# A change to a kernel

A Trainium2 kernel in Tile. Each change is traced through the code before it is run; then its result is given, and at the end why.

## The inputs

From the reference program:

~~~python
D_MODEL = 1024
BATCH = 1
SEQ = 512
DEPTH = 2
CHUNK = 64
N_A_LAYERS = max(1, DEPTH // 2)
N_B_LAYERS = DEPTH - N_A_LAYERS
A_HEADS = 16
A_HEAD_DIM = D_MODEL // A_HEADS
A_LEFT_CHUNKS = 8
A_BAND = (A_LEFT_CHUNKS + 1) * CHUNK
A_MAX_REL = 2 * CHUNK
B_HEADS = 16
B_NOPE_DIM = 64
B_ROPE_DIM = 32
B_V_DIM = 64
B_Q_LORA = 384
B_KV_LORA = 256
ROPE_THETA = 10000.0
Q_BLOCK = 128
FFN_DIM = 2816
CONV_WIDTH = 3
NORM_EPS = 1e-6
NEG_INF = -1e30
DEPTH_2 = 1
EPS = 1e-6
DA_HEADS = 8
DA_HEAD_DIM = 64
DA_WIDTH = DA_HEADS * 2 * DA_HEAD_DIM
ML_HEADS = 4
ML_WIDTH = D_MODEL
ML_HEAD_DIM = ML_WIDTH // ML_HEADS
CONV_WIDTH_2 = 4
D_FF = 2816
FFN_RES = 0.5
N_MOD = 9
_drawn_inputs = setup_inputs
def setup_inputs(seed=0):
    out = dict(first_inputs(seed))
    for name, value in second_inputs(seed + 1).items():
        if name != "x":
            out[name + "_2"] = value
    return out
def setup_inputs(seed=0):
    import zlib
    import numpy as np
    out = dict(_drawn_inputs(seed))
    spreads = {}
    factors = {'norm1_g': 8.0,
     'norm2_g': 5.805,
     'kv_mod_b': 8.0,
     'kv_norm_g': 8.0,
     'b_kv_lat_norm_g': 8.0,
     'b_q_norm_g': 8.0,
     'f_conv_b': 6.303,
     'final_g': 2.865,
     'lambda_q1_2': 45.939,
     'lambda_k1_2': 64.0,
     'lambda_q2_2': 14.592,
     'g_subln_2': 50.846,
     'conv_b_2': 8.0,
     'ml_skip_2': 95.714,
     'g_mlnorm_2': 79.021,
     'g_ff2_2': 11.09,
     'g_ff1_2': 5.992}
    for name, (base, spread) in spreads.items():
        noise = np.random.default_rng([zlib.crc32(name.encode()), seed]).standard_normal(out[name].shape)
        drawn = base * np.exp(spread * noise) if base else spread * noise
        out[name] = __import__('jax').numpy.asarray(drawn.astype(out[name].dtype))
    for name, factor in factors.items():
        out[name] = (out[name] * factor).astype(out[name].dtype)
    return out
~~~

## The kernel

This version passes the check below. Parts that the changes do not touch are left out, as marked.

~~~python
import math
from contextlib import ExitStack
import numpy as np
import concourse.bass as bass
import concourse.tile as tile
from concourse import mybir
from concourse.masks import make_identity
from concourse._compat import with_exitstack
F32 = mybir.dt.float32
F32R = mybir.dt.float32r
I32 = mybir.dt.int32
AF = mybir.ActivationFunctionType
ALU = mybir.AluOpType
PSUM = bass.MemoryType.PSUM
T = 512
P = 128
D = 1024
KD = 8
FF = 2816
KF = 22
CH = 64
NCH = T // CH
EPS = 1e-6
NEG = -1e30
BIG = 3.0e38
PARTS = [(0, 8), (8, 16), (16, 20)]
TAIL = 2
_COLS = [
# ... lines 29 to 36 left out
_OFF = {}
# ... lines 38 to 41 left out
NPAR = _n
def _blocks(w):
    k, n = w.shape
    return np.ascontiguousarray(
        w.reshape(k // P, P, n // P, P).transpose(2, 1, 0, 3).reshape(n // P, P, k)
    )
def _group(b, g):
    n, p, k = b.shape
    return np.ascontiguousarray(b.reshape(n // g, g, p, k).transpose(0, 2, 1, 3).reshape(n // g, p, g * k))
def _slab(w, cols, kts):
    k, n = w.shape
    a = w.reshape(k // P // kts, kts, P, n // cols, cols).transpose(3, 0, 2, 1, 4)
    return np.ascontiguousarray(a.reshape(n // cols, k // P // kts, P, kts * cols))
def _tail(w):
    return _group(_blocks(w[-TAIL * P:]), 4)
def _rows(w, k0, k1, g):
    return _group(_blocks(w[k0 * P:k1 * P]), g)
def _down(o, name, w):
    o[name + "0"] = _rows(w, 0, 8, 1)
    o[name + "1"] = _rows(w, 8, 16, 1)
    o[name + "2"] = _rows(w, 16, 20, 2)
    o[name + "t"] = _tail(w)
def _consts():
# ... lines 65 to 78 left out
    scanm = np.ascontiguousarray(np.stack([
        np.tile(np.where(first, 0.0, 1.0), (4, 1)), np.tile(np.where(first, NEG, 0.0), (4, 1)),
# ... lines 81 to 83 left out
    pl = np.zeros((4, 7, P), np.float32)
# ... lines 85 to 98 left out
def layout(i):
# ... lines 100 to 130 left out
    o["wkr"] = _blocks(np.tile(i["b_wkr"], (1, 4)))
# ... lines 132 to 159 left out
FULL = slice(0, T)
HALVES = (slice(0, T // 2), slice(T // 2, T))
class _Norm:
    def __init__(self, k, gs, sh):
        self.k, self.gs, self.sh = k, gs, sh
        self.accs = [k.tmp(tag="acc", bufs=3) for _ in range(2)]
        self.r, self.t = k.norm_tmps()
        self.u = [k.hl(k.gp, "u", 16) for _ in range(KD)]
    def stat(self, j, cs, fast=False):
        k = self.k
        if fast:
            ins = k.sq(self.accs[1], j, k.h[j], cs, first=j == 0)
        else:
            ins = k.sq(self.accs[j // 4], j, k.h[j], cs, eng=None if j // 4 else k.nc.gpsimd, first=j % 4 == 0)
        if j == 0 and cs.start == 0:
            k.lnexp(ins)
    def sums(self, cs):
        return self.k.colsum([(a, self.k.ones) for a in self.accs], cs)
    def apply(self, cs):
        k = self.k
        k.rsqrt(self.r, self.sums(cs), D, cs, self.t)
        self.write(cs)
    def write(self, cs):
        for j in range(KD):
            self.one(j, self.gs, cs)
    def one(self, j, gs, cs):
        k = self.k
        k.norm_mod(k.h[j], self.r, gs[:, j:j + 1], self.sh[:, j:j + 1], *self.u[j], cs,
                   k.nc.gpsimd if j % 2 else k.nc.vector)
class _Norm2(_Norm):
    def __init__(self, k, g, gs, sh):
        super().__init__(k, gs, sh)
        self.g = g
        self.gg = k.gp.tile([P, 8], F32, tag="gs", bufs=3, name="gg")
        k.nc.vector.tensor_tensor(self.gg, g, gs, ALU.mult)
        self.accs2 = [self.accs.pop(), k.tmp(tag="acc", bufs=3)]
        self.r1 = k.tmp(tag="rr", bufs=2)
    def stat(self, j, cs):
        k = self.k
        ins = k.sq(self.accs[0], j, k.h[j], cs, first=j == 0)
        if j == 0 and cs.start == 0:
            k.lnexp(ins)
        k.sq(self.accs2[j // 4], j, k.h[j], cs, self.g[:, j:j + 1], eng=None if j // 4 else k.nc.gpsimd,
             first=j % 4 == 0)
    def apply(self, cs):
        k, nc = self.k, self.k.nc
        ps = k.colsum([(a, k.epsones) for a in self.accs] + [(a, k.ones) for a in self.accs2], cs)
        k.rsqrt(self.r, ps, D, cs, self.t, eps=(k.eps2, EPS * EPS))
        for j in range(KD):
            self.one(j, self.gg, cs)
    def finish(self):
        k, nc = self.k, self.k.nc
        for cs in HALVES:
            k.rsqrt(self.r1, self.sums(cs), D, cs, self.t)
        for j in range(KD):
            h = k.h[j]
            nc.vector.scalar_tensor_tensor(h, h, self.g[:, j:j + 1], self.r1, ALU.mult, ALU.mult)
class _NormOut(_Norm):
    def __init__(self, k, g):
        self.k, self.g = k, g
        self.accs = [k.tmp(tag="acc", bufs=3) for _ in range(2)]
        self.r, self.t = k.norm_tmps()
    def write(self, cs):
        k, nc = self.k, self.k.nc
        for j in range(KD):
            h = k.h[j][:, cs]
            nc.vector.scalar_tensor_tensor(h, h, self.g[:, j:j + 1], self.r[:, cs], ALU.mult, ALU.mult)
            nc.sync.dma_start(k.out[j][:, cs], h)
class _K:
    def __init__(self, ctx, tc, a, out, dbg=None):
        self.tc, self.nc, self.a, self.out = tc, tc.nc, a, out
        self.dbg = dbg
        pool = lambda name, **k: ctx.enter_context(tc.tile_pool(name=name, bufs=1, **k))
        self.gp = pool("gp")
        self.ps = pool("ps", space=PSUM)
        self.dp = pool("dp", space=bass.MemoryType.DRAM)
        self.bg = []
    def col(self, name, j=0, n=1):
        return self.par[:, _OFF[name] + j: _OFF[name] + j + n]
    def tmp(self, shape=(P, T), dt=F32, tag="tmp", bufs=6):
        return self.gp.tile(list(shape), dt, tag=tag, bufs=bufs, name=tag)
    def pg(self, n=T, tag="g"):
        return self.ps.tile([P, n], F32, tag=tag, bufs={"g": 3, "s": 2, "t": 2, "o": 1}[tag], name="ps_" + tag)
    def wload(self, ap, n=1024):
        nc = self.nc
        r = self.gp.tile([P, 1024], F32, tag="wr", bufs=4, name="wr")
        nc.sync.dma_start(r[:, :n], ap)
        h = self.gp.tile([P, 1024], F32R, tag="wh", bufs=3, name="wh")
        l = self.gp.tile([P, 1024], F32R, tag="wl", bufs=3, name="wl")
        nc.scalar.copy(h[:, :n], r[:, :n])
        nc.vector.tensor_tensor(l[:, :n], r[:, :n], h[:, :n].bitcast(F32), ALU.subtract)
        return h, l
    def mm3(self, ps, wh, wl, xh, xl, start, stop):
        mm = self.nc.tensor.matmul
        mm(ps, wh, xh, start=start, stop=False)
        mm(ps, wh, xl, start=False, stop=False)
        mm(ps, wl, xh, start=False, stop=stop)
    def gemm(self, w, acts, off=0, tag="g"):
        ps = self.pg(tag=tag)
        n = len(acts)
        for k, (xh, xl) in enumerate(acts):
            s = slice(off + k * P, off + k * P + P)
            self.mm3(ps, w[0][:, s], w[1][:, s], xh, xl, k == 0, k == n - 1)
        return ps
    def split(self, src, h, l):
        self.nc.scalar.copy(h, src)
        self.nc.vector.tensor_tensor(l, src, h.bitcast(F32), ALU.subtract)
    def hl(self, pool, tag, bufs, src=None):
        h = pool.tile([P, T], F32R, tag=tag, bufs=bufs, name=tag + "h")
        l = pool.tile([P, T], F32R, tag=tag, bufs=bufs, name=tag + "l")
        if src is not None:
            self.split(src, h, l)
        return h, l
    def run_bg(self, n):
        for _ in range(min(n, len(self.bg))):
            self.bg.pop(0)()
    def sq(self, acc, j, src, cs=FULL, scale=1.0, eng=None, first=False):
        nc = self.nc
        if first:
            return nc.scalar.activation(acc[:, cs], src[:, cs], AF.Square, scale=scale)
        s = self.tmp(tag="sq", bufs=2)
        ins = nc.scalar.activation(s[:, cs], src[:, cs], AF.Square, scale=scale)
        (eng or nc.vector).tensor_tensor(acc[:, cs], acc[:, cs], s[:, cs], ALU.add)
        return ins
    def colsum(self, accs, cs=FULL, tag="s"):
        ps = self.pg(tag=tag)[:, :cs.stop - cs.start]
        for n, (acc, w) in enumerate(accs):
            self.nc.tensor.matmul(ps, w, acc[:, cs], start=n == 0, stop=n == len(accs) - 1)
        return ps
    def lnexp(self, ins):
        with self.tc.issue_after(ins.ins):
            self.preload = self.nc.scalar.preload_act_table_set("natural_log_exp_and_others")
    def rsqrt(self, r, ms, dim, cs, tmp, eps=None):
        nc = self.nc
        r, t = r[:, cs], tmp[:, cs]
        with self.tc.issue_after(self.preload.ins):
            nc.scalar.activation(r, ms, AF.Ln, bias=eps[0] if eps else self.eps, scale=1.0 / dim)
            nc.scalar.activation(r, r, AF.Exp, scale=-0.5)
        nc.vector.scalar_tensor_tensor(t, r, -0.5 / dim, r, ALU.mult, ALU.mult)
        nc.vector.scalar_tensor_tensor(t, ms, (eps[1] if eps else EPS) * dim, t, ALU.add, ALU.mult)
        nc.vector.scalar_tensor_tensor(r, t, 1.5, r, ALU.add, ALU.mult)
    def norm_tmps(self):
        return self.tmp(tag="rr", bufs=2), self.tmp(tag="nt", bufs=1)
    def norm_mod(self, src, r, gs, sh, h, l, cs=FULL, eng=None):
        nc = self.nc
        eng = eng or nc.vector
        t = self.tmp(tag="tn", bufs=2)[:, cs]
        nc.vector.scalar_tensor_tensor(t, src[:, cs], gs, r[:, cs], ALU.mult, ALU.mult)
# ... lines 308 to 330 left out
    def tail_weights(self, pool, tag, wname):
        nc = self.nc
        w = pool.tile([P, 4, 1024], F32R, tag=tag, name="tw")
        for q in range(2):
            r = self.gp.tile([P, 1024], F32, tag="wr", bufs=4, name="wr")
            nc.sync.dma_start(r, self.a[wname][q])
            self.split(r, w[:, q], w[:, 2 + q])
        return w
    def tail(self, tw, acts, gate, norm):
        for cs in HALVES:
            for j in range(8):
                ps = self.pg(tag="gsgtgstg"[j])[:, :T // 2]
                q, off = j // 4, (j % 4) * TAIL * P
                for k in range(TAIL):
                    s = slice(off + k * P, off + k * P + P)
                    self.mm3(ps, tw[:, q, s], tw[:, 2 + q, s], acts[k][0][:, cs], acts[k][1][:, cs],
                             k == 0, k == TAIL - 1)
                self.resid(j, ps, gate[:, j:j + 1], cs)
                norm.stat(j, cs)
            norm.apply(cs)
    def resid(self, j, ps, g, cs=FULL):
        self.nc.vector.scalar_tensor_tensor(self.h[j][:, cs], ps, g, self.h[j][:, cs], ALU.mult, ALU.add)
    def gemm_halves(self, ws, acts):
        pss = [self.pg() for _ in ws]
        for cs in HALVES:
            for w, ps in zip(ws, pss):
                for k, (xh, xl) in enumerate(acts):
                    s = slice(k * P, k * P + P)
                    self.mm3(ps[:, cs], w[0][:, s], w[1][:, s], xh[:, cs], xl[:, cs], k == 0, k == len(acts) - 1)
        return pss
    def gemv(self, j, cact, bias):
        nc = self.nc
        w = self.gp.tile([P, D], F32, tag="wr", bufs=4, name="wr")
        nc.sync.dma_start(w, self.a["mod"][j])
        nc.vector.tensor_tensor_reduce(w, w, cact, 1.0, 0.0, ALU.mult, ALU.add, accum_out=self.mods[:, j:j + 1])
        nc.vector.tensor_tensor(self.mods[:, j:j + 1], self.mods[:, j:j + 1], bias, ALU.add)
    def gain_scale(self, sc, g):
        nc = self.nc
        o = self.gp.tile([P, 8], F32, tag="gs", bufs=3, name="gs")
        nc.vector.scalar_tensor_tensor(o, sc, 1.0, g, ALU.add, ALU.mult)
        return o
    def softmax(self, pool, s, n, add, scale, pn):
        nc = self.nc
        st = self.gp.tile([P, 4], F32, tag="st", bufs=12, name="st")
        p = pool.tile([P, T], F32, tag="p", bufs=pn, name="p")
        nc.vector.tensor_tensor_reduce(p[:, :n], s[:, :n], add, -scale, BIG, ALU.add, ALU.min, accum_out=st[:, 0:1])
        nc.scalar.activation(p[:, :n], p[:, :n], AF.Exp, bias=st[:, 0:1], scale=-1.0, accum_out=st[:, 1:2])
        nc.vector.reciprocal(st[:, 2:3], st[:, 1:2])
        return p, st
    def head(self, pool, probs, v, m):
        nc = self.nc
        pth = pool.tile([P, 13, P], F32R, tag="pth", bufs=2, name="pth")
        ptl = pool.tile([P, 13, P], F32R, tag="ptl", bufs=2, name="ptl")
        for i in range(4):
            p = probs(i)
            t = self.pg(tag="t")
            for j in range(i + 1):
                nc.tensor.transpose(t[:, j * P:(j + 1) * P], p[:, j * P:(j + 1) * P], self.ident)
            sl = slice(i, 4 * i + 1, 3)
            self.split(t[:, :P * (i + 1)].rearrange("p (j q) -> p j q", q=P), pth[:, sl, :], ptl[:, sl, :])
        ps = self.pg(tag="o")
        o = ps[:m, :]
        for j in range(4):
# ... lines 394 to 396 left out
    def vsplit(self, pool, src):
        h = pool.tile([P, 4, P], F32R, tag="vs", bufs=4, name="vsh")
        l = pool.tile([P, 4, P], F32R, tag="vs", bufs=4, name="vsl")
        self.split(src, h, l)
        return h, l
    def pair_out(self, pool, dram, p, ps, e):
        if e == 0:
            self.o32 = pool.tile([P, T], F32, tag="o", bufs=2, name="o")
        self.nc.scalar.copy(self.o32[64 * e:64 * e + 64], ps[0:64, :])
        if e == 1 and p < 7:
            self.nc.sync.dma_start(dram[p], self.o32)
    def pairs_back(self, dram):
        oo = []
        for p in range(8):
            if p < 7:
                t = self.tmp(tag="tn", bufs=2)
                self.nc.sync.dma_start(t, dram[p])
            else:
                t = self.o32
            oo.append(self.hl(self.gp, "u", 16, t))
        return oo
    def build(self):
        nc, a, gp = self.nc, self.a, self.gp
        self.ones = gp.tile([P, P], F32, tag="ones", name="ones")
        nc.gpsimd.memset(self.ones, 1.0)
        self.onesr = gp.tile([P, P], F32R, tag="onesr", name="onesr")
        nc.vector.tensor_copy(self.onesr, self.ones)
        self.ident = gp.tile([P, P], F32, tag="ident", name="ident")
        make_identity(nc, self.ident)
        self.eps = gp.tile([P, 1], F32, tag="eps", name="eps")
        nc.gpsimd.memset(self.eps, EPS)
        self.eps2 = gp.tile([P, 1], F32, tag="eps2", name="eps2")
        nc.gpsimd.memset(self.eps2, EPS * EPS)
        self.epsones = gp.tile([P, P], F32, tag="epsones", name="epsones")
        nc.gpsimd.memset(self.epsones, EPS)
        self.par = gp.tile([P, NPAR], F32, tag="par", name="par")
        self.mods = gp.tile([P, 184], F32, tag="mods", name="mods")
        self.mask = gp.tile([P, T], F32, tag="mask", name="mask")
        nc.gpsimd.memset(self.mask, 0.0)
        nc.gpsimd.memset(self.mask[0:64, 448:512], NEG)
        self.h = [gp.tile([P, T], F32, tag=f"h{k}", name=f"h{k}") for k in range(KD)]
        with self.tc.tile_pool(name="ca", bufs=1) as ca:
            cact = self.c_act(ca, 0)
            nc.sync.dma_start(self.par[:, :56], a["par"][:, :56])
            for k in range(KD):
                nc.sync.dma_start(self.h[k][:, HALVES[0]], a["x"][k][:, HALVES[0]])
            m0, m1 = (lambda j: self.mods[:, 8 * j:8 * j + 8]), (lambda j: self.mods[:, 48 + 8 * j:56 + 8 * j])
            mk, ada = (lambda j: self.mods[:, 96 + 8 * j:104 + 8 * j]), (lambda j: self.mods[:, 112 + 8 * j:120 + 8 * j])
            norm = self.block_a(cact, m0)
            jobs = [(j, 0, "mod_b0") for j in range(40, 48)] + [(j, 96, "kv_mod_b") for j in range(96, 112)] + \
                   [(j, 48, "mod_b1") for j in range(48, 96)]
            self.bg = self.gemv_jobs(cact, jobs)
            with self.tc.tile_pool(name="pr", bufs=1) as pr:
                self.rope_tables(pr)
                norm = self.conv_ffn(0, norm, m0(5), 4, lambda: self.norm_of("kv_norm_g", mk(1), mk(0)))
                cact = self.c_act(ca, 1)
                norm = self.mla(norm, m1)
            self.bg = self.gemv_jobs(cact, [(j, 112, "b_ada") for j in range(112, 184)])
            norm = self.conv_ffn(1, norm, m1(5), 4, lambda: _Norm2(
                self, self.col("final_g", 0, 8), self.gain_scale(ada(1), self.col("g_ff1", 0, 8)), ada(0)))
        norm = self.swiglu("1", norm, ada(2), lambda: self.norm_of("g_mix", ada(4), ada(3)))
        norm = self.mix(norm, ada)
        self.swiglu("2", norm, ada(8), lambda: _NormOut(self, self.col("g_final", 0, 8)))
    def c_act(self, ca, j):
        nc = self.nc
        row = self.gp.tile([P, 1024], F32, tag="wr", bufs=4, name="crow")[0:1]
        nc.sync.dma_start(row, self.a["c"][j:j + 1, :])
        nc.scalar.activation(row, row, AF.Silu)
        c = ca.tile([P, D], F32, tag="cact", name="cact")
        for q in range(2):
            s = slice(q * 512, q * 512 + 512)
            ps = self.pg()
            nc.tensor.matmul(ps, self.ones[0:1, :], row[:, s], start=True, stop=True)
            nc.scalar.copy(c[:, s], ps)
        return c
    def gemv_jobs(self, cact, jobs):
        return [lambda j=j, j0=j0, b=b: self.gemv(j, cact, self.col(b, j - j0)) for j, j0, b in jobs]
    def norm_of(self, g, sc, sh):
        return _Norm(self, self.gain_scale(sc, self.col(g, 0, 8)), sh)
    def dump(self, name, tiles):
        if self.dbg and name in self.dbg:
            for k, t in enumerate(tiles):
                self.nc.sync.dma_start(self.dbg[name][k], t)
    def block_a(self, cact, m0):
        nc, a, gp = self.nc, self.a, self.gp
        gs = gp.tile([P, 8], F32, tag="gs", bufs=3, name="gs")
        norm = _Norm(self, gs, m0(0))
        u = norm.u
        with self.tc.tile_pool(name="pa", bufs=1) as pa:
            v32 = pa.tile([P, 4, 1024], F32, tag="v32", name="v32")
            def modulation(k):
                for j in (8 + k, k):
                    self.gemv(j, cact, self.col("mod_b0", j))
                nc.vector.scalar_tensor_tensor(gs[:, k:k + 1], self.mods[:, 8 + k:9 + k], 1.0,
                                               self.col("norm1_g0", k), ALU.add, ALU.mult)
            for cs in HALVES:
                for k in range(KD):
                    if cs.start:
                        nc.sync.dma_start(self.h[k][:, cs], a["x"][k][:, cs])
                    norm.stat(k, cs, fast=True)
                self.rsqrt(norm.r, self.colsum([(norm.accs[1], self.ones)], cs), D, cs, norm.t)
                if not cs.start:
                    modulation(0)
                    w = self.wload(a["wv"][0])
            nc.sync.dma_start(self.par[:, 56:], a["par"][:, 56:])
            banks = [self.pg(tag=c) for c in "gggsstto"]
            vps = [banks[2 * t:2 * t + 2] for t in range(4)]
            for k in range(KD):
                if k:
                    modulation(k)
                    w = self.wload(a["wv"][k])
                h, l = u[k]
                for q, cs in enumerate(HALVES):
                    norm.one(k, gs, cs)
                    for t in (2 * q, 2 * q + 1):
                        ts = slice(t * P, t * P + P)
                        for c in range(2):
                            ns = slice(c * 512, c * 512 + 512)
                            self.mm3(vps[t][c], h[:, ts], l[:, ts], w[0][:, ns], w[1][:, ns], k == 0, k == KD - 1)
            for t in range(4):
                for c in range(2):
                    cs = slice(c * 512, c * 512 + 512)
                    nc.scalar.copy(v32[:, t, cs], vps[t][c])
            self.bg = self.gemv_jobs(cact, [(j, 0, "mod_b0") for j in range(16, 40)])
            od = [self.dp.tile([P, T], F32, tag=f"oa{p}", name=f"oa{p}") for p in range(7)]
            for p in range(8):
                wq = self.wload(a["wqk"][2 * p])
                ps = self.gemm(wq, u)
                qh, ql = self.hl(pa, "q", 4)
                nc.scalar.activation(qh, ps, AF.Copy, scale=0.125)
                nc.vector.scalar_tensor_tensor(ql, ps, 0.125, qh.bitcast(F32), ALU.mult, ALU.subtract)
                wk = self.wload(a["wqk"][2 * p + 1])
                ps = self.gemm(wk, u)
                kh, kl = self.hl(pa, "k", 4, ps)
                v = self.vsplit(pa, v32[:, :, p * P:p * P + P])
                for e in range(2):
                    b = pa.tile([P, T], F32, tag="b", bufs=2, name="b")
                    nc.sync.dma_start(b, a["bias"][2 * p + e])
                    nc.gpsimd.memset(b[0:64, 448:512], NEG)
                    rs = slice(64 * e, 64 * e + 64)
                    def probs(i):
                        n = P * (i + 1)
                        s = self.pg(tag="s")
                        qs = slice(i * P, i * P + P)
                        self.mm3(s[:, :n], qh[rs, qs], ql[rs, qs], kh[rs, :n], kl[rs, :n], True, True)
                        pr, st = self.softmax(pa, s, n, b[:, 384 - P * i:512], 1.0, 4)
                        nc.vector.tensor_scalar(pr[:, :n], pr[:, :n], st[:, 2:3], None, ALU.mult)
                        return pr
                    self.pair_out(pa, od, p, self.head(pa, probs, [x[:, :, rs] for x in v], 64), e)
                self.run_bg(3)
            out = self.branch_out(pa, od, "wo", m0(2), lambda: self.norm_of("norm2_g0", m0(4), m0(3)))
        self.dump("ha", self.h)
        return out
    def branch_out(self, pool, od, w, gate, mk_norm):
        tw = self.tail_weights(pool, "v32", w + "t")
        oo = self.pairs_back(od)
        for j in range(8):
            x = self.wload(self.a[w][j], 768)
            self.resid(j, self.gemm(x, oo[:6]), gate[:, j:j + 1])
        norm = mk_norm()
        self.tail(tw, oo[6:], gate, norm)
        return norm
    def conv_ffn(self, l, norm, gate, nbg, mk_norm):
        nc, a, gp = self.nc, self.a, self.gp
        u = norm.u
        cw = lambda tap, j: self.col(f"cw{l}", 44 * tap + j)
        def hidden(pf, f, hid):
            ws = [self.wload(a[f"fin{l}"][f + KF * half]) for half in range(2)]
            pss = self.gemm_halves(ws, u) if f == 0 else None
            y = []
            for half in range(2):
                j = f + KF * half
                ps = pss[half] if pss else self.gemm(ws[half], u)
                t = pf.tile([P, T], F32, tag="cv", bufs=6, name="cv")
                nc.scalar.activation(t, ps, AF.Identity, bias=self.col(f"cb{l}", j), scale=cw(2, j))
# ... lines 572 to 581 left out
    def ffn(self, hidden, wd, gate, mk_norm):
        with self.tc.tile_pool(name="pf", bufs=1) as pf:
            for pi, (f0, f1) in enumerate(PARTS):
# ... lines 585 to 593 left out
                for j in range(8):
                    if j % g == 0:
                        w = self.wload(self.a[f"{wd}{pi}"][j // g])
                    self.resid(j, self.gemm(w, hid, (j % g) * n * P), gate[:, j:j + 1])
            self.run_bg(1000)
            norm = mk_norm()
            self.tail(tw, last, gate, norm)
        return norm
    def rope(self, pool, ps, cos, sin, h, l):
        nc = self.nc
        s = pool.tile([P, T], F32, tag="rt", bufs=2, name="rt")
        nc.vector.stream_shuffle(s, ps, [(j + 16) % 32 for j in range(32)])
        t = pool.tile([P, T], F32, tag="rt", bufs=2, name="rt")
        nc.vector.tensor_tensor(t, ps, cos, ALU.mult)
        nc.vector.tensor_tensor(s, s, sin, ALU.mult)
        nc.vector.tensor_tensor(t, t, s, ALU.add)
        self.split(t, h, l)
    def rope_tables(self, pr):
        nc, a = self.nc, self.a
        hpi = pr.tile([P, 1], F32, tag="hpi", name="hpi")
        nc.gpsimd.memset(hpi, math.pi / 2)
        sgn = pr.tile([P, 1], F32, tag="sgn", name="sgn")
# ... lines 616 to 619 left out
        self.cos = pr.tile([P, T], F32, tag="cos", name="cos")
        self.sin = pr.tile([P, T], F32, tag="sin", name="sin")
        with self.tc.tile_pool(name="pq", bufs=1) as pool:
            pi32 = pool.tile([P, T], I32, tag="pos", name="pos")
            nc.sync.dma_start(pi32, a["pos"].to_broadcast([P, T]))
            ang = pool.tile([P, T], F32, tag="ang", name="ang")
            nc.vector.tensor_copy(ang, pi32)
            nc.vector.tensor_scalar(ang, ang, self.col("inv_freq"), None, ALU.mult)
            n = pool.tile([P, T], F32, tag="n", name="n")
# ... lines 629 to 642 left out
    def mla(self, norm, m1):
        nc, a, gp = self.nc, self.a, self.gp
        with self.tc.tile_pool(name="pm", bufs=1) as pm:
# ... lines 646 to 649 left out
            for ps in self.gemm_halves(ws, u):
                t = pm.tile([P, T], F32, tag="k", bufs=4, name="lat")
                nc.scalar.copy(t, ps)
                ck32.append(t)
            w = self.wload(a["wkr"][0])
            psk = self.gemm(w, u)
            gs1 = self.gain_scale(m1(1), self.col("norm1_g1", 0, 8))
            u1 = [self.hl(gp, "u", 16) for _ in range(KD)]
# ... lines 658 to 661 left out
            for j in range(3):
                w = self.wload(a["wdq"][j])
                t = pm.tile([P, T], F32, tag="q", bufs=4, name="lat")
                nc.scalar.copy(t, self.gemm(w, u1))
                cq32.append(t)
            ck = self.latent_norm(ck32, 256, "lat_g")
            v32 = pm.tile([P, 4, 1024], F32, tag="v32", name="v32")
            for c in range(2):
                w = self.wload(a["wuv"][c])
                for t in range(4):
                    ts = slice(t * P, t * P + P)
                    ps = self.pg()
                    for k in range(2):
                        ks = slice(k * 512, k * 512 + 512)
                        self.mm3(ps, ck[k][0][:, ts], ck[k][1][:, ts], w[0][:, ks], w[1][:, ks], k == 0, k == 1)
                    cs = slice(c * 512, c * 512 + 512)
                    nc.scalar.copy(v32[:, t, cs], ps)
            cq = self.latent_norm(cq32, 384, "q_norm_g")
            scale = (64 + 32) ** -0.5
            od = [self.dp.tile([P, T], F32, tag=f"ob{p}", name=f"ob{p}") for p in range(7)]
            for p in range(8):
# ... lines 683 to 685 left out
                if p % 2 == 0:
                    wuq = self.wload(a["wuq"][p // 2], 768)
                    qr = self.hl(gp, "u", 16)
                    self.rope(pm, self.gemm(wqr, cq, 384 * ((p // 2) % 2)), cos, sin, *qr)
                kn = self.hl(pm, "k", 4, self.gemm(wuk, ck, 256 * (p % 4)))
                qn = self.hl(pm, "q", 4, self.gemm(wuq, cq, 384 * (p % 2)))
                v = self.vsplit(pm, v32[:, :, p * P:p * P + P])
                for e in range(2):
# ... lines 694 to 696 left out
                    def probs(i):
                        n = P * (i + 1)
                        s = self.pg(tag="s")
                        qs = slice(i * P, i * P + P)
                        self.mm3(s[:, :n], qn[0][rs, qs], qn[1][rs, qs], kn[0][rs, :n], kn[1][rs, :n], True, False)
                        self.mm3(s[:, :n], qr[0][rr, qs], qr[1][rr, qs], kr[0][rr, :n], kr[1][rr, :n], False, True)
                        pr, st = self.softmax(pm, s, n, self.mask[:, 384 - P * i:512], scale, 4)
                        nc.vector.tensor_scalar(pr[:, :n], pr[:, :n], st[:, 2:3], None, ALU.mult)
                        return pr
# ... lines 706 to 709 left out
    def swiglu(self, n, norm, gt, mk_norm):
        nc, a, gp = self.nc, self.a, self.gp
        u = norm.u
        hg = gp.tile([P, 8], F32, tag="hg", bufs=2, name="hg")
        nc.vector.tensor_scalar(hg, gt, 0.5, None, ALU.mult)
        def hidden(pf, f, hid):
            if f == 1 and isinstance(norm, _Norm2):
                norm.finish()
            ws = [self.wload(a[f"w{n}{c}"][f]) for c in "gu"]
            pss = self.gemm_halves(ws, u) if f == 0 else [self.gemm(w, u) for w in ws]
            t = pf.tile([P, T], F32, tag="cv", bufs=4, name="cv")
            nc.scalar.activation(t, pss[0], AF.Silu)
            nc.vector.tensor_tensor(t, pss[1], t, ALU.mult)
            hid.append(self.hl(pf, "hid", 24, t))
# ... lines 724 to 726 left out
    def mix(self, norm, ada):
        nc, a, gp = self.nc, self.a, self.gp
        u = norm.u
        with self.tc.tile_pool(name="px", bufs=1) as px:
            mg = self.diff(u, px)
            self.mlstm(u, mg)
            with self.tc.tile_pool(name="pt", bufs=1) as pt:
# ... lines 734 to 736 left out
                for j in range(8):
                    w = self.wload(a["wout"][j], 768)
                    self.resid(j, self.gemm(w, mm[:6]), gt[:, j:j + 1])
                norm = self.norm_of("g_ff2", ada(7), ada(6))
                self.tail(tw, mm[6:], gt, norm)
        self.dump("hx", self.h)
        return norm
    def mlstm(self, u, mg):
        nc, a, gp = self.nc, self.a, self.gp
        dram = {n: [self.dp.tile([P, T], F32, tag=f"{n}{j}", name=f"{n}{j}") for j in range(8)]
                for n in ("mv", "xc", "xs", "so", "sg", "y")}
        for n in ("mq", "mk"):
            dram[n] = [self.dp.tile([4, P, T], F32, tag=f"{n}{h}", name=f"{n}{h}") for h in range(4)]
        with self.tc.tile_pool(name="pl", bufs=1) as pl:
            plc = pl.tile([4, 7 * P], F32, tag="plc", name="plc")
            nc.sync.dma_start(plc, a["pl"])
            tri = pl.tile([P, P], F32, tag="tri", name="tri")
            nc.sync.dma_start(tri, a["tri"])
            slr = [pl.tile([P, T], F32, tag="slr", bufs=2, name="slr") for _ in range(2)]
            for q in range(2):
                nc.sync.dma_start(slr[q], a["slr"][q])
            brow = pl.tile([4, T], F32, tag="brow", name="brow")
            self.ml_prep(pl, u, dram, plc, slr, brow)
            self.ml_heads(pl, u, mg, dram, plc, tri, slr, brow)
    def ml_prep(self, pp, u, dram, plc, slr, b):
        nc, a = self.nc, self.a
        wr = self.gp.tile([P, 1024], F32, tag="wr", bufs=4, name="wif32")
# ... lines 764 to 767 left out
        wif = pp.tile([P, 24, 40], F32R, tag="wifr", name="wifr")
        nc.scalar.copy(wif, wif32)
        nc.vector.tensor_tensor(wif[:, :, 32:40], wif32[:, :, 32:40], wif[:, :, 0:8].bitcast(F32), ALU.subtract)
        big = lambda: pp.tile([P, T], F32, tag="stg", bufs=5, name="stg")
        gps = self.pg(tag="s")
        def conv(j):
            w = self.wload(a["wxm"][j])
            ps = self.gemm(w, u, tag="t")
            x = pp.tile([P, 4, T], F32R, tag="xs", bufs=4, name="xs")
            self.split(ps, x[:, 0], x[:, 1])
# ... lines 778 to 786 left out
        def project(h, xs):
            for ni, n in enumerate("vqk"):
                w = self.wload(a[f"wm{n}"][h], 512)
                for e in range(2):
                    ps = self.gemm(w, [x[n != "v"] for x in xs], 256 * e)
                    if n == "v":
                        t = big()
                        nc.scalar.copy(t, ps)
                        nc.sync.dma_start(dram["mv"][2 * h + e], t)
                        x = self.hl(pp, "qk", 6, t)
# ... lines 797 to 810 left out
        for j in range(8):
# ... lines 812 to 814 left out
            t = big()
            nc.scalar.activation(t, self.gemm(w, u), AF.Sigmoid)
            nc.sync.dma_start(dram["so"][j], t)
            x = big()
# ... lines 819 to 821 left out
    def ml_gates(self, pp, gps, plc, slr, b):
        nc, a = self.nc, self.a
        rows = [x[0:8, q] for x in [pp.tile([P, 4, T], F32, tag="xs", bufs=4, name="rows") for _ in range(2)]
                for q in range(4)]
        row = lambda name: rows.pop()
        gl = row("gl_")
        nc.scalar.copy(gl, gps[32:40, :])
        gt = row("gt")
        nc.vector.scalar_tensor_tensor(gt, gps[0:8, :], self.col("b_if")[0:8], gl, ALU.add, ALU.add)
# ... lines 831 to 846 left out
        sml = pp.tile([4, 32], F32, tag="sml", name="sml")
# ... lines 848 to 856 left out
        def spread():
            psd = self.pg(tag="t")
            nc.tensor.matmul(psd[:, 0:8], plc[:, 2 * P:3 * P], sml[:, 8:16], start=True, stop=True)
            dz = pp.tile([P, 24], F32, tag="dz", name="dz")
# ... lines 861 to 863 left out
            nc.vector.tensor_tensor_scan(dz[:, 17:24], dz[:, 8:15], dz[:, 0:7], 0.0, ALU.mult, ALU.add)
            ps = self.pg(tag="s")
            nc.tensor.matmul(ps, plc[:, 0:P], ig, start=True, stop=True)
            nc.vector.tensor_tensor(slr[0], ps, slr[0], ALU.add)
            ps = self.pg(tag="s")
            nc.tensor.matmul(ps, plc[:, P:2 * P], cm, start=True, stop=True)
            nc.vector.tensor_tensor(slr[1], ps, slr[1], ALU.add)
            nc.vector.tensor_tensor(c3(slr[1]), c3(slr[1]), dz[:, 16:24].unsqueeze(2).to_broadcast([P, 8, CH]), ALU.add)
        return spread
    def ml_heads(self, pl, u, mg, dram, plc, tri, slr, b):
        nc, a, gp = self.nc, self.a, self.gp
        def back(n, j):
            t = pl.tile([P, T], F32, tag="stg", bufs=5, name=n)
            nc.sync.dma_start(t, dram[n][j])
            return t
        def back4(n, h):
            t = pl.tile([P, 4, T], F32R, tag="xs", bufs=4, name=n)
            nc.gpsimd.dma_start(t, dram[n][h].rearrange("b p t -> p b t"))
            return [(t[:, e], t[:, 2 + e]) for e in range(2)]
        tiny = pl.tile([P, 1], F32, tag="tiny", name="tiny")
        nc.gpsimd.memset(tiny, 1e-36)
        lneps = pl.tile([P, 1], F32, tag="lneps", name="lneps")
        nc.gpsimd.memset(lneps, math.log(2 * EPS))
        def scores(h):
            ksl, qsl = back4("mk", h), back4("mq", h)
            x = pl.tile([P, 4, T], F32R, tag="xs", bufs=4, name="sw").rearrange("p a t -> p (a t)")
            x2 = pl.tile([P, T], F32R, tag="qk", bufs=6, name="sw2")
            sw = [(x[:, 0:512], x[:, 512:1024]), (x[:, 1024:1408], x[:, 1408:1792]),
                  (x2[:, 0:256], x2[:, 256:512]), (x[:, 1792:1920], x[:, 1920:2048])]
            hr = slice(32 * h, 32 * h + 10)
            for j in range(4):
                n = T - P * j
                js = slice(P * j, P * j + P)
                s = self.pg(tag="s")
                for e in range(2):
                    self.mm3(s[:, :n], ksl[e][0][:, js], ksl[e][1][:, js], qsl[e][0][:, P * j:], qsl[e][1][:, P * j:],
                             e == 0, e == 1)
                ar = self.pg(tag="t")
                nc.tensor.matmul(ar[:, :n], slr[0][hr, js], slr[1][hr, P * j:], start=True, stop=True)
                nc.vector.tensor_tensor(ar[:, :P], ar[:, :P], tri, ALU.add)
                wt = pl.tile([P, T], F32, tag="wt", bufs=2, name="wt")
                nc.scalar.activation(wt[:, :n], ar[:, :n], AF.Exp)
                nc.vector.scalar_tensor_tensor(wt[:, :n], s[:, :n], 1.0 / 16.0, wt[:, :n], ALU.mult, ALU.mult)
                self.split(wt[:, :n], *sw[j])
            return sw
        def values(h):
            v32 = [back("mv", 2 * h + e) for e in range(2)]
            vt = []
            for tp in range(2):
                ps = self.pg(tag="s")
                for t2 in range(2):
                    for e in range(2):
                        t = 2 * tp + t2
                        nc.tensor.transpose(ps[:, 256 * t2 + P * e:256 * t2 + P * e + P],
                                            v32[e][:, t * P:t * P + P], self.ident)
                vt.append(self.hl(pl, "qk", 6, ps))
            return vt
        def output(h, sw, vt):
            num = []
            for e in range(2):
                ps = self.pg()
                for j in range(4):
                    vs = slice(256 * (j % 2) + P * e, 256 * (j % 2) + P * e + P)
                    self.mm3(ps[:, P * j:], vt[j // 2][0][:, vs], vt[j // 2][1][:, vs], *sw[j], j == 0, j == 3)
                num.append(ps)
            den = self.pg(tag="o")
            for j in range(4):
                for q in range(2):
                    nc.tensor.matmul(den[:, P * j:], self.onesr, sw[j][q], start=j + q == 0, stop=j + q == 4)
            return num, den
        def normed(h, num, den):
            em = self.pg()
            nc.tensor.matmul(em, plc[:, (3 + h) * P:(4 + h) * P], b, start=True, stop=True)
            et = pl.tile([P, T], F32, tag="dt", bufs=1, name="et")
            ins = nc.scalar.activation(et, em, AF.Exp, bias=lneps, scale=2.0)
            if h == 0:
                self.lnexp(ins)
            acc = self.tmp(tag="acc", bufs=3)
            nc.scalar.activation(acc, den, AF.Square, scale=math.sqrt(2 * EPS))
            nc.vector.tensor_tensor(acc, acc, et, ALU.max)
            for e in range(2):
                self.sq(acc, e, num[e])
            r, t = self.norm_tmps()
            self.rsqrt(r, self.colsum([(acc, self.ones)], tag="o"), 256, FULL, t, eps=(tiny, 1e-36))
            y = []
            for e in range(2):
                j = 2 * h + e
                so, xs = back("so", j), back("xs", j)
                t = self.tmp(tag="tn", bufs=2)
                nc.vector.scalar_tensor_tensor(t, num[e], self.col("g_mlnorm", j), r, ALU.mult, ALU.mult)
                nc.vector.tensor_tensor(t, t, so, ALU.mult)
                nc.vector.tensor_tensor(t, t, xs, ALU.add)
                if h < 3:
                    nc.sync.dma_start(dram["y"][j], t)
                y.append(t)
            return y
        def gate(j):
            w = self.wload(a["wgb"][j])
            t = pl.tile([P, T], F32, tag="stg", bufs=5, name="sg")
            nc.scalar.copy(t, self.gemm(w, u))
            nc.sync.dma_start(dram["sg"][j], t)
        sw, vt = scores(0), values(0)
        for h in range(4):
            gate(2 * h)
            nxt = scores(h + 1) if h < 3 else None
            gate(2 * h + 1)
            o = output(h, sw, vt)
            if h < 3:
                vt = values(h + 1)
            y = normed(h, *o)
            sw = nxt
        ybs = [self.hl(gp, "u", 16, back("y", j)) for j in range(6)] + [self.hl(gp, "u", 16, t) for t in y]
        for js in ((0, 1, 2), (3, 4, 5), (6, 7)):
            ws = [self.wload(a["wpb"][j]) for j in js]
            pss = [self.pg() for _ in js]
            for ks in ((0, 6), (6, 8)):
                for w, ps in zip(ws, pss):
                    for k in range(*ks):
                        s = slice(k * P, k * P + P)
                        self.mm3(ps, w[0][:, s], w[1][:, s], *ybs[k], k == 0, k == 7)
            for j, ps in zip(js, pss):
                t = back("sg", j)
                nc.scalar.activation(t, t, AF.Sigmoid)
                nc.vector.tensor_tensor(t, ps, t, ALU.mult)
                nc.vector.tensor_tensor(mg[j], mg[j], t, ALU.add)
    def diff(self, u, px):
        nc, a, gp = self.nc, self.a, self.gp
        ya = []
        y32 = [px.tile([P, T], F32, tag="mg", bufs=8, name="y") for _ in range(8)]
        with self.tc.tile_pool(name="pd", bufs=1) as pd:
            cos = pd.tile([P, T], F32, tag="cos", name="cos")
            sin = pd.tile([P, T], F32, tag="sin", name="sin")
            nc.sync.dma_start(cos, a["ropec"][0])
            nc.sync.dma_start(sin, a["ropec"][1])
            lv = pd.tile([P, 4, 64], F32, tag="lv", name="lv")
            for j in range(4):
                nc.sync.dma_start(lv[:, j], a["lam"][j:j + 1, :].to_broadcast([P, 64]))
            lc = pd.tile([P, 4], F32, tag="lc", name="lc")
            for j in range(2):
                nc.vector.tensor_tensor_reduce(lv[:, 2 * j], lv[:, 2 * j], lv[:, 2 * j + 1], 1.0, 0.0, ALU.mult,
                                               ALU.add, accum_out=lc[:, j:j + 1])
            nc.scalar.activation(lc[:, 0:2], lc[:, 0:2], AF.Exp)
            nc.vector.tensor_tensor(lc[:, 2:3], lc[:, 1:2], lc[:, 0:1], ALU.subtract)
            nc.vector.tensor_scalar(lc[:, 2:3], lc[:, 2:3], -0.2, None, ALU.add)
            gsub = pd.tile([P, 1], F32, tag="gsub", name="gsub")
            nc.vector.tensor_scalar(gsub, self.col("g_subln"), 0.8, None, ALU.mult)
            for hd in range(8):
                if hd % 2 == 0:
                    ws = [self.wload(a["dv"][hd // 2, kk]) for kk in range(2)]
                    v32 = pd.tile([P, 4, 256], F32, tag="v32", bufs=1, name="v32")
                    for t in range(4):
                        ts = slice(t * P, t * P + P)
                        ps = self.pg()[:, :256]
                        for k in range(KD):
                            w, ks = ws[k // 4], slice((k % 4) * 256, (k % 4) * 256 + 256)
                            self.mm3(ps, u[k][0][:, ts], u[k][1][:, ts], w[0][:, ks], w[1][:, ks], k == 0, k == 7)
                        nc.scalar.copy(v32[:, t], ps)
                v = self.vsplit(pd, v32[:, :, (hd % 2) * P:(hd % 2) * P + P])
                qk = []
                for q in range(2):
                    w = self.wload(a["dqk"][2 * hd + q])
                    x = self.hl(pd, "qk", 6)
                    self.rope(pd, self.gemm(w, u), cos, sin, *x)
                    qk.append(x)
                (qh, ql), (kh, kl) = qk
                def probs(i):
                    n = P * (i + 1)
                    qs = slice(i * P, i * P + P)
                    pp = []
                    for c in range(2):
                        rs = slice(64 * c, 64 * c + 64)
                        s = self.pg(tag="s")
                        self.mm3(s[:, :n], qh[rs, qs], ql[rs, qs], kh[rs, :n], kl[rs, :n], True, True)
                        pp.append(self.softmax(pd, s, n, self.mask[:, 384 - P * i:512], 0.125, 4))
                    (p0, s0), (p1, s1) = pp
                    nc.vector.tensor_scalar(p0[:, :n], p0[:, :n], s0[:, 2:3], None, ALU.mult)
                    nc.vector.tensor_tensor(s1[:, 3:4], s1[:, 2:3], lc[:, 2:3], ALU.mult)
                    nc.vector.scalar_tensor_tensor(p0[:, :n], p1[:, :n], s1[:, 3:4], p0[:, :n], ALU.mult, ALU.add)
                    return p0
                ops = self.head(pd, probs, v, P)
                nc.scalar.copy(y32[hd], ops)
                sq = pd.tile([P, T], F32, tag="hn", bufs=2, name="hs")
                nc.scalar.activation(sq, ops, AF.Square)
                r = pd.tile([P, T], F32, tag="hn", bufs=2, name="hr")
                self.rsqrt(r, self.colsum([(sq, self.ones)], tag="o"), 128, FULL, sq)
                nc.vector.scalar_tensor_tensor(y32[hd], y32[hd], gsub, r, ALU.mult, ALU.mult)
            ga = [self.gemm(self.wload(a["wga"][j]), u) for j in range(2)]
            slots = [("qk", 6)] * 6 + [("vs", 4)] * 4 + [("p", 4)] * 4 + [("rt", 2)] * 2
            yas = []
            for j, y in enumerate(y32):
                h, l = [pd.tile([P, T], F32R, tag=t, bufs=n, name="yh") for t, n in slots[2 * j:2 * j + 2]]
# ... lines 1055 to 1057 left out
            for j in range(8):
                t = pd.tile([P, T], F32, tag="hn", bufs=2, name="sg")
                nc.scalar.activation(t, ga.pop(0), AF.Sigmoid)
                m = px.tile([P, T], F32, tag="mg", bufs=8, name="mg")
                nc.vector.tensor_tensor(m, self.gemm(self.wload(a["wpa"][j]), yas), t, ALU.mult)
                mg.append(m)
                if j < 6:
                    ga.append(self.gemm(self.wload(a["wga"][j + 2]), u))
        return mg
@with_exitstack
def body(ctx, tc, a, out, dbg=None):
    _K(ctx, tc, a, out, dbg).build()
def kernel(**inputs):
# ... lines 1071 to 1074 left out
    aps = {
        n: nc.dram_tensor(n, v.shape, mybir.dt.from_np(v.dtype), kind="ExternalInput").ap()
        for n, v in arrays.items()
    }
    out = nc.dram_tensor("out_0_dram", (KD, P, T), F32, kind="ExternalOutput").ap()
# ... lines 1080 to 1085 left out
~~~

## The check

Each version is built for the chip and then run in the instruction-level simulator with its race detector on. The run must end, and the outputs must be finite and agree with the reference within bounds. A version can fail by a data race, a semaphore race, a deadlock, NaN or inf, wrong values, a read of memory that it has not written, or a refusal by the build. The simulator fills memory that was never written with NaN and refuses most reads of bytes that still belong to an earlier tile. Tile gives a tile its slot at its first write; tiles of one tag take their slots in the order in which the code first writes them, while other ready work may be reordered; a deadlock over slots is found when the kernel is built. The race detector takes semaphore waits and drains, with what follows from them, as order. Queue order serves between TensorE's matmuls and transposes, except in the row-tile case below; on another engine it does not order a compute instruction's write after an earlier compute instruction's read, whatever the distance. It also counts as data races, when nothing orders them, two engines on one PSUM bank and 32-partition quadrant, reads included; two matmuls from different row tiles of one tiling mode into one bank and quadrant; and two Pool instructions in which different Q7 cores both read or both write the same 16 partitions, the cores being counted from each operand's start partition. A wait on an engine's compute instruction covers its earlier compute instructions. Most reads of SBUF or PSUM bytes last written under another tensor's name are refused, padding included.

## Change 1, to the kernel above

~~~diff
--- before.py
+++ after.py
@@ -239,7 +239,7 @@
     def tmp(self, shape=(P, T), dt=F32, tag="tmp", bufs=6):
         return self.gp.tile(list(shape), dt, tag=tag, bufs=bufs, name=tag)
     def pg(self, n=T, tag="g"):
-        return self.ps.tile([P, n], F32, tag=tag, bufs={"g": 3, "s": 2, "t": 2, "o": 1}[tag], name="ps_" + tag)
+        return self.ps.tile([P, n], F32, tag=tag, bufs={"g": 2, "s": 3, "t": 2, "o": 1}[tag], name="ps_" + tag)
     def wload(self, ap, n=1024):
         nc = self.nc
         r = self.gp.tile([P, 1024], F32, tag="wr", bufs=4, name="wr")
@@ -499,7 +499,7 @@
                     modulation(0)
                     w = self.wload(a["wv"][0])
             nc.sync.dma_start(self.par[:, 56:], a["par"][:, 56:])
-            banks = [self.pg(tag=c) for c in "gggsstto"]
+            banks = [self.pg(tag=c) for c in "ggssstto"]
             vps = [banks[2 * t:2 * t + 2] for t in range(4)]
             for k in range(KD):
                 if k:
@@ -973,7 +973,7 @@
             y = normed(h, *o)
             sw = nxt
         ybs = [self.hl(gp, "u", 16, back("y", j)) for j in range(6)] + [self.hl(gp, "u", 16, t) for t in y]
-        for js in ((0, 1, 2), (3, 4, 5), (6, 7)):
+        for js in ((0, 1), (2, 3), (4, 5), (6, 7)):
             ws = [self.wload(a["wpb"][j]) for j in js]
             pss = [self.pg() for _ in js]
             for ks in ((0, 6), (6, 8)):
~~~

### Trace

1. The hunks.
- `pg`: PSUM tag "g" goes from 3 slots to 2, and tag "s" from 2 to 3. Tags "t" (2) and "o" (1) stay.
- `block_a`: `banks` takes the tags "ggssstto" in place of "gggsstto".
- `ml_heads`: the `wpb` projection runs in four groups of two `j`. This touches `pss` (tag "g") and "wh"/"wl".

2. Space. Each tile is [128, 512] fp32, which is 2048 bytes, one bank. The total is 2+3+2+1 = 8 banks, the number the Trainium skill gives under "PSUM — Partial Sum Buffer". It fits exactly.

3. `banks`. Eight tiles are live over the whole `k` loop: g×2, s×3, t×2, o×1, equal to the new counts. `vps[0]`=(g,g), `vps[1]`=(s,s), `vps[2]`=(s,t), `vps[3]`=(t,o). Earlier holders are the `c_act` "g" tiles, freed by `nc.scalar.copy(c[:, s], ps)`, and two `colsum` "s" tiles, freed by `rsqrt`. Neither depends on `banks`, so all eight get slots.

4. `wpb` groups. Trip (0,1) takes two "g" tiles, each summed over k = 0..7 with `start` at 0, then read by `nc.vector.tensor_tensor(t, ps, t, ALU.mult)`. Trips (2,3) to (6,7) reuse the slots after those reads. All eight `j` are covered with two slots.

5. The remaining question is whether any untouched place holds three "g" tiles at once. The users, in program order:
- `block_a` head loop: one `gemm` at a time, read at once by the `qh`/`ql` or `hl` split.
- `tail` with "gsgtgstg": each `ps` is read by `resid` straight away.
- `conv_ffn.hidden` and `swiglu.hidden`: `ws` has two entries, so two tiles are live. In `swiglu`, `Silu` frees `pss[0]` and the multiply frees `pss[1]`.
- `mla`: the `ws` given to `gemm_halves` is left out; the printed tiles other than `psk` are read at once.
- The reader of `psk` and parts of `ffn`, `conv`, `project` and `latent_norm` are left out, and nothing here rests on them.

6. The end of `diff`. `ga = [self.gemm(self.wload(a["wga"][j]), u) for j in range(2)]` writes G0 and G1, which take both "g" slots. Trip j=0:
- `nc.scalar.activation(t, ga.pop(0), AF.Sigmoid)` reads G0 and frees its slot.
- `self.gemm(... a["wpa"][0] ..., yas)` writes W0 into that slot, and the multiply into `m` frees it again.
- `ga.append(...)` writes G2 there.

At j=1 the Sigmoid frees G1, W1 takes that slot, and G3 follows it. At j=5, G7 is appended last. Trips 6 and 7 only drain. At most two tiles are live, and each Sigmoid needs only an "hn" slot freed by the multiply of trip j−2. No cycle forms here.

7. `output` and `normed`, h=0. `output` runs `ps = self.pg()` for e = 0 and 1 and returns both in `num`, so N0 and N1 hold the two "g" slots. `den` is tag "o". `values(1)` uses "s". Then `normed` begins with `em = self.pg()`, default tag "g", written by `nc.tensor.matmul(em, plc[...], b, ...)`. In code order the "g" tiles are gate(0), gate(1), N0, N1, `em`. First writes within a tag follow code order, so `em` cannot take a slot ahead of N0 and N1. It needs one of them released.

8. Can N0 or N1 be released without `em`? Their readers are:
- `self.sq(acc, e, num[e])`, whose Square could run early;
- `nc.vector.scalar_tensor_tensor(t, num[e], self.col("g_mlnorm", j), r, ...)`, the last reader.

The last reader needs `r`. `r` comes from `self.rsqrt(r, self.colsum([(acc, self.ones)], tag="o"), ...)`, which reads `acc`. `acc` passes through `nc.vector.tensor_tensor(acc, acc, et, ALU.max)`. `et` is written by `nc.scalar.activation(et, em, AF.Exp, ...)`, which reads `em`. The chain is `em` write → free "g" slot → last read of N0 or N1 → `r` → `acc` → `et` → `em` write. With three slots `em` took the third. With two, the chain is a cycle made of data dependencies and slot order, which no reordering breaks.

9. The third "s" slot only adds room. Users name the tag and allocate fresh tiles, and no index depends on the count.

10. Weighing. Space, `banks`, the `wpb` groups and the `ga` ring close on their printed lines. The cycle in step 8 is certain on every schedule at h=0 of `ml_heads`. A slot deadlock is found when the kernel is built, before any simulation, so no race or value fault can come first. Any shortage of "g" in the omitted lines would be of the same class. The forecast is a deadlock on tag "g" at `em = self.pg()`.

Verdict before the run: it deadlocks (chance of passing: 2 in 100).

### Result

The version deadlocked.

~~~text
DeadlockException: Deadlock detected!
Tile wh_19165 (needed by I-19167, InstTensorCopy from kernel.py::249) is waiting for a slot of tag 'wh' (without tag= or offset=, a tile's tag is its name) of pool 'gp' (bufs=3); all of that tag's slots are held by wh_18834, wh_18934, wh_19065.
Tile ps_g_18791 (needed by I-18792, InstMatmult from kernel.py::936) is waiting for a slot of tag 'g' of pool 'ps' (bufs=2); all of that tag's slots are held by ps_g_18734, ps_g_18747.
Tile wr_19485 (needed by I-19486, InstDMACopy from kernel.py::246) is waiting for a slot of tag 'wr' (without tag= or offset=, a tile's tag is its name) of pool 'gp' (bufs=4); all of that tag's slots are held by wr_19163, wr_19294, wr_19328, wr_19479.
Tile wt_19143 (needed by I-19144, InstActivation from kernel.py::905) is waiting for a slot of tag 'wt' (without tag= or offset=, a tile's tag is its name) of pool 'pl' (bufs=2); all of that tag's slots are held by wt_19113, wt_19128.
If the tiles on a line above must be live at the same time, raise bufs= for their tag or give some of them another tag.
  line 1080, in kernel: with tile.TileContext(nc) as tc:
~~~

## Trying a fix

Step 8 found this fault: `ps_g_18791`, wanted by the matmul at kernel.py::936, is `em`; the holders `ps_g_18734` and `ps_g_18747` are N0 and N1, filling `bufs=2`. The `wh`, `wr` and `wt` lines are likely work queued behind it. `em` needs a bank outside "g"; the third "s" bank supplies one.

~~~diff
--- before.py
+++ after.py
@@ -933,5 +933,5 @@
             return num, den
         def normed(h, num, den):
-            em = self.pg()
+            em = self.pg(tag="s")
             nc.tensor.matmul(em, plc[:, (3 + h) * P:(4 + h) * P], b, start=True, stop=True)
             et = pl.tile([P, T], F32, tag="dt", bufs=1, name="et")
~~~

With `em` on "s", only N0 and N1 need "g". The earlier "s" tiles come from `scores` and `values`, and their readers do not need `em`; `et` then frees its bank. The PSUM total stays eight banks, and `colsum` on "o" still follows the Square that frees `den`. The printed `pss` and `ga` uses fit two slots. What remains is a changed schedule exposing a race or a shortage in later code, a modest risk. Chance of passing: 85 in 100.

The patched version passed the check.

The run confirms that the patch cures the deadlock, with both new counts kept; it was not run on a chip. `em` now takes its turn among the "s" tiles of `values` and the next `scores`, which gives up some of the room that the third "s" bank added. The forecast's "only N0 and N1 need "g"" is false: `gate` and `pss` also take "g" tiles, but none has to be live beside both. No other printed place needs mending.

## Why change 1 failed

The rule comes from the code and the message: a tag with `bufs=2` holds two live tiles, and a third waits until one of them has had its last read. If the last read of each of them depends on the waiting tile, no reordering by Tile can help, since tiles of one tag take their slots in the order in which the code first writes them. Before the change these lines were protected by `"g": 3`: two `num` tiles plus `em` make three.

On a chip. The build stops while the instructions are being ordered, so no program exists and nothing reaches a chip.

The trace in hindsight. Steps 7 and 8 decided it and hold, and the message agrees with them. The list of users in step 5 omits, among others, `branch_out`, the `gemm` calls of `ffn`, the head loop of `diff`, the `gemm` under the Sigmoid of `ml_prep` and the `wout` loop of `mix`; in the printed code each of these needs only one "g" tile at a time. Step 5 left open the `ws` of `mla`, the reader of `psk` and the omitted parts of `ffn`, `conv`, `project` and `latent_norm`. The patched version keeps `"g": 2` and leaves those lines alone, which settles that none of them runs short of "g" slots; it also bears out steps 3, 4 and 6.

To carry over. When a change lowers `bufs` for a tag, in PSUM or in SBUF, count the live tiles at every call that allocates that tag, including untouched calls that reach it through a default argument such as `self.pg()`. Where the count exceeds the new `bufs`, follow the holders' last reads to see whether they depend on the tile that is waiting.
